# A change to a kernel

A Trainium2 kernel in Tile for eight cores. Each change is traced through the code before it is run; then its result is given, and at the end why.

## The inputs

From the reference program:

~~~python
D_MODEL = 1024
BATCH = 1
SEQ = 4096
DEPTH = 1
HEAD_DIM = 64
ATTN_WIDTH = D_MODEL // 2
N_ATTN_HEADS = ATTN_WIDTH // HEAD_DIM
SG_WIDTH = D_MODEL // 2
SG_GROUP_DIM = 64
N_SG_GROUPS = SG_WIDTH // SG_GROUP_DIM
SG_CHUNK = 128
MEM_WIDTH = D_MODEL // 2
N_MEM_HEADS = 4
MEM_HEAD_DIM = MEM_WIDTH // N_MEM_HEADS
N_MEM = 256
D_MIX = ATTN_WIDTH + SG_WIDTH + MEM_WIDTH
IN_WIDTHS = (ATTN_WIDTH, ATTN_WIDTH, ATTN_WIDTH, ATTN_WIDTH,
             2 * SG_WIDTH, SG_WIDTH,
             MEM_WIDTH, MEM_WIDTH)
IN_WIDTH = sum(IN_WIDTHS)
DILATED_CONFIGS = ((128, 1), (512, 4), (2048, 16))
BAND_BLOCK = 64
N_REL_BUCKETS = 32
REL_MAX_DISTANCE = 1024
EPS = 1e-6
NEG_BIG = -1e30
kernel_name = "hybrid_dilated_sgu_memory_layer"
_first_inputs = setup_float32
_narrow_inputs = setup_float32
~~~

The reference program's inputs, by name, type and shape, before any split over the cores:

~~~text
x: bfloat16 [1, 4096, 1024]
mem: bfloat16 [1, 256, 1024]
norm_g: bfloat16 [1, 1024]
mem_norm_g: bfloat16 [1, 1024]
w_in: bfloat16 [1, 1024, 4608]
sg_ln_g: bfloat16 [1, 512]
sg_ln_b: bfloat16 [1, 512]
sg_w: bfloat16 [1, 8, 128, 128]
sg_b: bfloat16 [1, 8, 128]
w_mem_kv: bfloat16 [1, 1024, 1024]
w_out: bfloat16 [1, 1536, 1024]
rel_bias: bfloat16 [32, 8]
final_norm_g: bfloat16 [1024]
~~~

## The kernel

This version passes the check below.

~~~python
import math
from contextlib import ExitStack
import ml_dtypes
import numpy as np
import concourse.bass as bass
from concourse import mybir
from concourse.libnrt import PhysicalAddress, get_dma_mask_from_physical, logical_to_physical_core_id
F32 = mybir.dt.float32
BF = mybir.dt.bfloat16
ACT = mybir.ActivationFunctionType
ALU = mybir.AluOpType
AX = mybir.AxisListType
BIG = 1.0e30
BRK = -1.0
GROUPS = [list(range(8))]
CFG = ((1, 1, 32), (4, 4, 8), (16, 16, 2))
def input_shard_spec():
    all8 = ("core_a", "core_b", "hbm")
    return {"rel_bias": (None, all8), "w_mem_kv": (None, None, all8)}
def _bucket(rel):
    half, max_exact = 16, 8
    ret = (rel > 0).astype(np.int32) * half
    n = np.abs(rel)
    large = max_exact + (np.log(np.maximum(n, 1).astype(np.float32) / max_exact)
                         / math.log(1024 / max_exact) * (half - max_exact)).astype(np.int32)
    large = np.minimum(large, half - 1)
    return (ret + np.where(n < max_exact, n, large)).astype(np.int32)
def _onehot():
    oh = np.zeros((32, 3 * 129), np.float32)
    rel = np.arange(129) - 64
    for c, (d, _, _) in enumerate(CFG):
        b = _bucket(rel * d)
        oh[b, c * 129 + np.arange(129)] = 1.0
    return oh
def kernel(tc, ins, outs):
    ET = mybir.EngineType
    with tc.manual_schedule(engines={ET.PE, ET.DVE, ET.Activation, ET.SP, ET.Pool}):
        _body(tc, ins, outs)
def send_rows(tc, ogs, prepare):
    nc = tc.nc
    full = list(ogs)
    with tc.collective(replica_groups=GROUPS, shared_outs=full, sems=len(ogs), alternate_barrier_sems=True) as cc:
        cc.wait_entry_barrier(synchronizes=full)
        ob = prepare()
        for part in range(len(ogs)):
            for arm in tc.SwitchCoreId([mybir.EngineType.Pool], n=512):
                base = arm.logical - arm.logical % 8
                def phys(r):
                    return logical_to_physical_core_id(base + r, arm.node_id_4, trn_type="TRN2")
                masks = [get_dma_mask_from_physical(phys(r), phys(0)) for r in range(8)]
                r = arm.logical % 8
                dst = PhysicalAddress.from_phys(phys(0))
                if part == 0:
                    w = 1024 // len(ogs)
                    for h in range(len(ogs)):
                        cc.remote_dma(ogs[h][:, r, :], ob[:, w * h:w * h + w], remote_sem=cc.sems[h], pid=dst.pnc,
                                      routing_id=arm.pa.rid, dma_engine_mask=masks[r])
                if r == 0:
                    cc.wait_inc(cc.sems[part], sum(bin(m).count("1") for m in masks), acquire=[full[part]])
def _body(tc, ins, outs):
    nc = tc.nc
    x, mem, w_in = ins["x"], ins["mem"], ins["w_in"]
    out = outs[0]
    with ExitStack() as st:
        E = st.enter_context
        cst = E(tc.tile_pool(name="cst", bufs=1))
        wp = E(tc.tile_pool(name="wp", bufs=5))
        wop = E(tc.tile_pool(name="wop", bufs=3))
        wk = E(tc.tile_pool(name="wk", bufs=2))
        w1 = E(tc.tile_pool(name="w1", bufs=1))
        wk3 = E(tc.tile_pool(name="wk3", bufs=2))
        wk4 = E(tc.tile_pool(name="wk4", bufs=4))
        pj = E(tc.tile_pool(name="pj", bufs=2, space=bass.MemoryType.PSUM))
        ps = E(tc.tile_pool(name="ps", bufs=3, space=bass.MemoryType.PSUM))
        wk8 = E(tc.tile_pool(name="wk8", bufs=7))
        pt = E(tc.tile_pool(name="pt", bufs=2, space=bass.MemoryType.PSUM))
        po = E(tc.tile_pool(name="po", bufs=1, space=bass.MemoryType.PSUM))
        dr = E(tc.tile_pool(name="dr", bufs=1, space=bass.MemoryType.DRAM))
        eye = nc.inline_tensor(np.eye(128, dtype=np.float32).astype(ml_dtypes.bfloat16))
        oh_d = nc.inline_tensor(_onehot().astype(ml_dtypes.bfloat16))
        ident = cst.tile([128, 128], BF, name="ident")
        nc.scalar.dma_start(out=ident[:], in_=eye[:])
        gT = cst.tile([128, 8], BF, name="gT")
        nc.scalar.dma_start(out=gT[:], in_=ins["norm_g"][0].rearrange("(k p) -> p k", p=128))
        oh = w1.tile([32, 387], BF, name="z")
        nc.scalar.dma_start(out=oh[:], in_=oh_d[:])
        rb = cst.tile([32, 1], BF, name="rb")
        nc.scalar.dma_start(out=rb[:], in_=ins["rel_bias"][:, :])
        mhalf = cst.tile([128, 4], F32, name="mhalf")
        nc.gpsimd.memset(mhalf[:], -0.5)
        pid = nc.sync.partition_id()
        xt = []
        for t in range(4):
            xx = cst.tile([128, 1024], BF, name=f"x{t}")
            nc.sync.dma_start(out=xx[:], in_=x[0, bass.ds(pid * 128 + 1024 * t, 128), :])
            xt.append(xx)
        def wload(c0):
            w = wp.tile([128, 8, 512], BF, name="w")
            nc.sync.dma_start(out=w[:], in_=w_in[0, :, c0:c0 + 512].rearrange("(k p) n -> p k n", p=128))
            return w
        wq = wload(0)
        wk_ = wload(512)
        wv = wload(1024)
        bB1 = wp.tile([128, 4096], BF, name="w")
        sv = bB1[:, 0:2048].rearrange("p (s t e) -> p s t e", s=8, t=4)
        memx = bB1[:, 2048:4096].rearrange("p (m d) -> p m d", m=2)
        sq = wop.tile([64, 8, 512], BF, name="wo")
        sk = wop.tile([64, 8, 512], BF, name="wo")
        bB2 = wop.tile([128, 4096], BF, name="wo")
        hmT = bB2[:, 0:2048].rearrange("p (k m) -> p k m", k=8)
        wm = bB2[:, 2048:3072].rearrange("p (k n) -> p k n", k=8)
        sgw = bB2[:, 3072:4096].rearrange("p (g q) -> p g q", g=8)
        mgT = cst.tile([128, 8], BF, name="mgT")
        nc.sync.dma_start(out=mgT[:], in_=ins["mem_norm_g"][0].rearrange("(k p) -> p k", p=128))
        nc.sync.dma_start(out=memx, in_=mem[0].rearrange("(m p) d -> p m d", p=128))
        nc.sync.dma_start(out=wm, in_=ins["w_mem_kv"][0].rearrange("(k p) n -> p k n", p=128))
        nc.sync.dma_start(out=sgw, in_=ins["sg_w"][0].rearrange("g p q -> p g q"))
        wvv = wload(2560)
        sgb = cst.tile([128, 8], BF, name="sgb")
        nc.sync.dma_start(out=sgb[:], in_=ins["sg_b"][0].rearrange("g p -> p g"))
        lng = cst.tile([128, 512], BF, name="lng")
        lnb = cst.tile([128, 512], BF, name="lnb")
        nc.sync.dma_start(out=lng[:], in_=ins["sg_ln_g"][0:1, :].to_broadcast([128, 512]))
        nc.sync.dma_start(out=lnb[:], in_=ins["sg_ln_b"][0:1, :].to_broadcast([128, 512]))
        def rstd_of(ssq, n, scale, name):
            v = wk.tile([128, n], F32, name=name + "v")
            nc.vector.tensor_scalar(v[:], ssq, scale, 1e-6, ALU.mult, ALU.add)
            r = wk.tile([128, n], F32, name=name + "r")
            nc.gpsimd.tensor_tensor(r[:], v[:], mhalf[:, 0:n], ALU.pow)
            return r
        hT = cst.tile([128, 8, 512], BF, name="hT")
        xr = []
        ssqs = []
        for t in range(4):
            junk = w1.tile([128, 1024], BF, name="junk")
            ssq = wk4.tile([128, 1], F32, name="ssq")
            nc.scalar.activation(junk[:], xt[t][:], ACT.Square, accum_out=ssq[:])
            ssqs.append(ssq)
        def x_rstd(t):
            v = wk4.tile([128, 1], F32, name="xrv")
            nc.vector.tensor_scalar(v[:], ssqs[t][:], 1.0 / 1024, 1e-6, ALU.mult, ALU.add)
            r = wk4.tile([128, 1], F32, name="xrr")
            nc.gpsimd.tensor_tensor(r[:], v[:], mhalf[:, 0:1], ALU.pow)
            xr.append(r)
        tps = {}
        def x_scale(t):
            xs = wk.tile([128, 1024], BF, name="xs")
            nc.vector.tensor_scalar(xs[:], xt[t][:], xr[t][:], None, ALU.mult)
            tp = pt.tile([128, 8, 128], BF, name="pt")
            for k in range(8):
                nc.tensor.transpose(tp[:, k, :], xs[:, 128 * k:128 * k + 128], ident[:])
            tps[t] = tp
        def x_out(t):
            nc.vector.tensor_tensor(hT[:, :, 128 * t:128 * t + 128], tps[t][:],
                                    gT[:].unsqueeze(2).to_broadcast([128, 8, 128]), ALU.mult)
        rbB = wk.tile([32, 128], BF, name="at")
        nc.vector.memset(rbB[:], -1.0)
        gy = cst.tile([128, 8, 512], BF, name="gy")
        vt = gy[:].rearrange("p a b -> p (a b)").bitcast(F32)[:, 0:1152].rearrange("p (c t) -> p c t", c=3)
        nc.gpsimd.memset(vt, BIG)
        V1 = cst.tile([128, 33, 1, 65], BF, name="V1")
        V4 = cst.tile([128, 9, 4, 65], BF, name="V4")
        V16 = cst.tile([128, 3, 16, 65], BF, name="V16")
        Vs = (V1, V4, V16)
        vm = cst.tile([128, 2, 4, 129], BF, name="vm")
        pL = [cst.tile([128, 4, 256], BF, name=f"pL{i}") for i in range(2)]
        def pool_init():
            for V in Vs:
                nc.gpsimd.memset(V[:, :, :, 64:65], 2.0)
                nc.gpsimd.memset(V[0:64, 0, :, 0:64], 0.0)
            for V, m in ((V1, 32), (V4, 8), (V16, 2)):
                nc.gpsimd.memset(V[64:128, m, :, :], 0.0)
            nc.gpsimd.memset(vm[:, :, :, 128:129], 2.0)
            for p in pL:
                nc.gpsimd.memset(p[:, :, 0:64], 0.0)
        x_rstd(0)
        x_rstd(1)
        x_scale(0)
        x_rstd(2)
        x_scale(1)
        x_out(0)
        x_rstd(3)
        x_scale(2)
        x_out(1)
        x_scale(3)
        x_out(2)
        x_out(3)
        pool_init()
        nc.vector.tensor_scalar(rbB[:], rbB[:], rb[:], None, ALU.mult)
        acc = ps.tile([128, 512], F32, name="S")
        nc.tensor.matmul(acc[:, 0:387], rbB[:], oh[:], start=True, stop=True)
        nc.vector.tensor_copy(vt[:, :, 0:129], acc[:, 0:387].rearrange("p (c t) -> p c t", c=3))
        vtd = dr.tile([128 * 1152], F32, name="vtd")
        nc.sync.dma_start(out=vtd[:].rearrange("(p f) -> p f", p=128), in_=vt.rearrange("p c t -> p (c t)"))
        Bt = cst.tile([128, 3, 256], F32, name="Bt")
        for c in range(3):
            a = vtd[384 * c:384 * c + 127 * 1151 + 256]
            src = bass.AP(tensor=a.tensor, offset=a.offset, ap=[[1151, 128], [1, 256]])
            nc.sync.dma_start(out=Bt[:, c, :], in_=src)
        QK2 = cst.tile([128, 2, 4, 8, 128], BF, name="QKT")
        nc.gpsimd.memset(QK2[64:128], 0.0)
        QKT = QK2[0:64]
        V_d = dr.tile([4096, 64], BF, name="V_d")
        mssq = wk.tile([128, 2], F32, name="mssq")
        mxs = {}
        def m_scale(m):
            xs = wk.tile([128, 1024], BF, name="xs")
            nc.vector.tensor_scalar(xs[:], memx[:, m, :], mr[:, m:m + 1], None, ALU.mult)
            mxs[m] = xs
        def m_out(m):
            tp = pt.tile([128, 8, 128], BF, name="pt")
            for k in range(8):
                nc.tensor.transpose(tp[:, k, :], mxs[m][:, 128 * k:128 * k + 128], ident[:])
            nc.vector.tensor_tensor(hmT[:, :, 128 * m:128 * m + 128], tp[:],
                                    mgT[:].unsqueeze(2).to_broadcast([128, 8, 128]), ALU.mult)
        sgT = bB1[:, 2048:3072].rearrange("p (g q) -> p g q", g=8)
        for a, w in ((0, wq), (1, wk_)):
            for b in range(4):
                if a == 1 and b == 0:
                    for m in range(2):
                        junk = w1.tile([128, 1024], BF, name="junk")
                        nc.scalar.activation(junk[:], memx[:, m, :], ACT.Square, accum_out=mssq[:, m:m + 1])
                    mr = rstd_of(mssq[:], 2, 1.0 / 1024, "mr")
                if a == 1 and 1 <= b <= 2:
                    m_scale(b - 1)
                if a == 1 and b >= 2:
                    m_out(b - 2)
                acc = pj.tile([128, 512], F32, name="pj")
                for k in range(8):
                    nc.tensor.matmul(acc[:], w[:, k, 128 * b:128 * b + 128], hT[:, k, :], start=(k == 0), stop=(k == 7))
                sc = -0.125 if a == 0 else 1.0
                nc.scalar.mul((sq, sk)[a][:, 2 * b, :], acc[0:64, :], sc)
                nc.vector.tensor_scalar((sq, sk)[a][:, 2 * b + 1, :], acc[64:128, :], sc, None, ALU.mult)
        with tc.collective(replica_groups=GROUPS, shared_outs=[QKT], sems=1) as cc:
            inc = 0
            for a, src in ((0, sq), (1, sk)):
                inc += cc.remote_dma_broadcast_einops(
                    QKT[:, a], src[:].rearrange("e s (t i) -> e s t i", t=4),
                    remote_sem=cc.sems[0], rearrange="R e S t i -> S e t R i")
            cc.wait_inc(cc.sems[0], inc, acquire=[QKT])
        QTf = QK2[:, 0].rearrange("e t r i -> e (t r i)")
        KTf = QK2[:, 1].rearrange("e t r i -> e (t r i)")
        for t in range(4):
            acc = pj.tile([128, 512], F32, name="pj")
            for k in range(8):
                nc.tensor.matmul(acc[:], hT[:, k, 128 * t:128 * t + 128], wv[:, k, :], start=(k == 0), stop=(k == 7))
            if t == 1:
                tp = pt.tile([128, 8, 128], BF, name="pt")
                for g in range(8):
                    nc.tensor.transpose(tp[:, g, :], sgw[:, g, :], ident[:])
                nc.vector.tensor_copy(sgT, tp[:])
            eng = nc.scalar.copy if t % 2 else nc.vector.tensor_copy
            eng(sv[:, :, t, :], acc[:].rearrange("p (s e) -> p s e", s=8))
        with tc.collective(replica_groups=GROUPS, shared_outs=[V_d[:]], sems=1) as cc:
            inc = cc.remote_dma_broadcast_einops(
                V_d[:].rearrange("(t r p) e -> t r p e", t=4, r=8), sv,
                remote_sem=cc.sems[0], rearrange="R p S t e -> S t R p e")
            cc.wait_inc(cc.sems[0], inc, acquire=[V_d[:]])
        acc = pj.tile([128, 512], F32, name="pj")
        for k in range(8):
            nc.tensor.matmul(acc[:, 0:256], wm[:, k, :], hmT[:, k, :], start=(k == 0), stop=(k == 7))
        kvs = wk.tile([128, 256], BF, name="at")
        nc.scalar.copy(kvs[:], acc[:, 0:256])
        kvT = cst.tile([128, 8, 256], BF, name="kvT")
        with tc.collective(replica_groups=GROUPS, shared_outs=[kvT[:]], sems=1) as cc:
            inc = cc.remote_dma_broadcast_einops(kvT[:], kvs[:], remote_sem=cc.sems[0], repeat="R p m -> S p R m")
            cc.wait_inc(cc.sems[0], inc, acquire=[kvT[:]])
        def proj_half(w, t, acc, half):
            for k in range(4 * half, 4 * half + 4):
                nc.tensor.matmul(acc[:], hT[:, k, 128 * t:128 * t + 128], w[:, k, :], start=(k == 0), stop=(k == 7))
        def proj(w, t):
            acc = pj.tile([128, 512], F32, name="pj")
            proj_half(w, t, acc, 0)
            proj_half(w, t, acc, 1)
            return acc
        ya = [cst.tile([128, 8, 64], BF, name=f"ya{t}") for t in range(4)]
        ym = [gy[:, t, :] for t in range(4)]
        ys = [cst.tile([128, 512], BF, name=f"ys{t}") for t in range(4)]
        ga = [gy[:, 4 + t, :] for t in range(4)]
        wu = wload(2048)
        def mixing(t, vh, u):
            acc = pj.tile([128, 512], F32, name="pj")
            for g in range(8):
                nc.tensor.matmul(acc[:, 64 * g:64 * g + 64], sgT[:, g, :], vh[:, 64 * g:64 * g + 64], start=True, stop=True)
            mx = wk.tile([128, 8, 64], F32, name="tf")
            nc.vector.tensor_tensor(mx[:], acc[:].rearrange("p (g e) -> p g e", g=8), sgb[:].unsqueeze(2).to_broadcast([128, 8, 64]), ALU.add)
            nc.vector.scalar_tensor_tensor(ys[t][:], mx[:].rearrange("p g e -> p (g e)"), 0.5, u[:], ALU.mult, ALU.mult)
        def vv_unit(t):
            vv = wk.tile([128, 512], BF, name="yg")
            nc.scalar.activation(vv[:], proj(wvv, t)[:], ACT.Gelu_apprx_tanh)
            bs = wk.tile([128, 6], F32, name="bs")
            nc.vector.bn_stats(bs[:], vv[:])
            mv = wk.tile([128, 2], F32, name="mv")
            nc.vector.bn_aggr(mv[:], bs[:])
            r = rstd_of(mv[:, 1:2], 1, 1.0, "lr")
            vh = wk.tile([128, 512], BF, name="mpT")
            nc.vector.tensor_scalar(vh[:], vv[:], mv[:, 0:1], r[:], ALU.subtract, ALU.mult)
            nc.vector.tensor_tensor(vh[:], vh[:], lng[:], ALU.mult)
            nc.vector.tensor_tensor(vh[:], vh[:], lnb[:], ALU.add)
            return vh
        def u_unit(t):
            u = wk.tile([128, 512], BF, name="mp")
            nc.scalar.activation(u[:], proj(wu, t)[:], ACT.Gelu_apprx_tanh)
            return u
        vh0 = vv_unit(0)
        vh1 = vv_unit(1)
        wqm = wload(3584)
        wgm = wload(4096)
        for q, (m, p0) in enumerate(((0, 64), (1, 0), (1, 64), (2, 0))):
            nc.sync.dma_start(out=V16[p0:p0 + 64, m, :, 0:64], in_=V_d[1024 * q:1024 * q + 1024].rearrange("(p r) e -> p r e", r=16))
        v4 = V_d[:].rearrange("(m h p r) e -> h r p m e", m=8, h=2, r=4)
        for r4 in range(4):
            nc.sync.dma_start(out=V4[64:128, 0:8, r4, 0:64], in_=v4[0, r4])
            nc.sync.dma_start(out=V4[0:64, 1:9, r4, 0:64], in_=v4[1, r4])
        v1 = V_d[:].rearrange("(m h p) e -> h p m e", h=2, p=64)
        nc.sync.dma_start(out=V1[64:128, 0:32, 0, 0:64], in_=v1[0])
        nc.sync.dma_start(out=V1[0:64, 1:33, 0, 0:64], in_=v1[1])
        u = u_unit(0)
        mixing(0, vh0, u)
        vh2 = vv_unit(2)
        u = u_unit(1)
        mixing(1, vh1, u)
        vh3 = vv_unit(3)
        u = u_unit(2)
        mixing(2, vh2, u)
        u3 = u_unit(3)
        qmT = cst.tile([128, 4, 512], BF, name="qmT")
        def gate_unit(w, t, dst, mul=False):
            acc = pj.tile([128, 512], F32, name="pj")
            proj_half(w, t, acc, 0)
            yield 1.05
            proj_half(w, t, acc, 1)
            th = wk.tile([128, 512], F32, name="tf")
            nc.scalar.activation(th[:], acc[:], ACT.Tanh, scale=0.5)
            yield 1.05
            if mul:
                gb = wk.tile([128, 512], BF, name="yg")
                nc.vector.scalar_tensor_tensor(gb[:], th[:], 1.0, acc[:], ALU.add, ALU.mult)
                nc.gpsimd.tensor_tensor(dst[:], gb[:], dst[:], ALU.mult)
            else:
                nc.vector.scalar_tensor_tensor(dst[:], th[:], 1.0, acc[:], ALU.add, ALU.mult)
            gated.add(id(dst))
        gated = set()
        def qm_unit(h):
            acc = pj.tile([128, 512], F32, name="pj")
            for k in range(8):
                nc.tensor.matmul(acc[:], wqm[:, k, 128 * h:128 * h + 128], hT[:, k, :], start=(k == 0), stop=(k == 7))
                if k == 3:
                    yield 1.05
            nc.scalar.mul(qmT[:, h, :], acc[:], -(128.0 ** -0.5))
            yield 1.05
        def mem_kv_unit():
            tp = pt.tile([128, 8, 128], BF, name="pt")
            for h in range(4):
                for m in range(2):
                    nc.tensor.transpose(tp[:, 4 * m + h, :], kvT[:, 4 + h, 128 * m:128 * m + 128], ident[:])
            for m in range(2):
                nc.vector.tensor_copy(vm[:, m, :, 0:128], tp[:, 4 * m:4 * m + 4, :])
            yield 0.6
        mem_p, mem_pT = {}, {}
        def mem_S(u):
            t, h2 = u // 2, u % 2
            S = ps.tile([128, 2, 256], F32, name="S")
            for hh in range(2):
                h = 2 * h2 + hh
                nc.tensor.matmul(S[:, hh, :], qmT[:, h, 128 * t:128 * t + 128], kvT[:, h, :], start=True, stop=True)
            mt = wk.tile([128, 2], F32, name="mmt")
            nc.vector.tensor_reduce(mt[:], S[:], AX.X, ALU.min)
            p = wk.tile([128, 2, 256], BF, name="mp")
            for hh in range(2):
                nc.scalar.activation(p[:, hh, :], S[:, hh, :], ACT.Exp, bias=mt[:, hh:hh + 1], scale=-1.0)
            mem_p[u] = p
        def mem_T(u):
            p = mem_p.pop(u)
            T = pt.tile([128, 4, 128], BF, name="pt")
            for hh in range(2):
                for m in range(2):
                    nc.tensor.transpose(T[:, 2 * hh + m, :], p[:, hh, 128 * m:128 * m + 128], ident[:])
            pT = wk.tile([128, 4, 128], BF, name="mpT")
            nc.scalar.copy(pT[:], T[:])
            mem_pT[u] = pT
        def mem_O(u):
            t, h2 = u // 2, u % 2
            pT = mem_pT.pop(u)
            o = po.tile([128, 2, 129], F32, name="o")
            for hh in range(2):
                h = 2 * h2 + hh
                for m in range(2):
                    nc.tensor.matmul(o[:, hh, :], pT[:, 2 * hh + m, :], vm[:, m, h, :], start=(m == 0), stop=(m == 1))
            assert id(ym[t]) in gated
            rl = wk.tile([128, 2], F32, name="rl")
            nc.vector.reciprocal(rl[:], o[:, :, 128])
            for hh in range(2):
                h = 2 * h2 + hh
                sl = ym[t][:, 128 * h:128 * h + 128]
                nc.vector.scalar_tensor_tensor(sl, o[:, hh, 0:128], rl[:, hh:hh + 1], sl, ALU.mult, ALU.mult)
        wo = []
        def wo_load(k3):
            w = wop.tile([128, 4, 1024], BF, name="wo")
            nc.sync.dma_start(out=w[:], in_=ins["w_out"][0, 512 * k3:512 * k3 + 512, :].rearrange("(k p) n -> p k n", p=128))
            wo.append(w)
        def filler():
            mixing(3, vh3, u3)
            yield 0.3
            wgs = wload(3072)
            wga = wload(1536)
            for k3 in range(3):
                wo_load(k3)
            yield from qm_unit(0)
            yield from mem_kv_unit()
            for h in range(1, 4):
                yield from qm_unit(h)
            for t in range(3):
                yield from gate_unit(wgm, t, ym[t])
                yield from gate_unit(wgs, t, ys[t], mul=True)
                if t == 0:
                    yield from gate_unit(wga, 0, ga[0])
            yield from gate_unit(wgm, 3, ym[3])
            while 0 not in merged or merged[0] > now[0] - 2:
                yield None
            yield from gateB(0)
            yield from trA(0)
            yield from trB(0)
            accs[0] = [pj.tile([128, 512], F32, name="pj")[:] for _ in range(2)]
            for n in range(2):
                for k in range(12):
                    nc.tensor.matmul(accs[0][n], yTs[0][:, k, :], wo[k // 4][:, k % 4, 512 * n:512 * n + 512], start=(k == 0), stop=(k == 11))
                    if k % 4 == 3:
                        yield 1.05
                        if k == 11:
                            z_add(0, n)
            yield BRK
            yield from norm(0)
            yield from gate_unit(wgs, 3, ys[3], mul=True)
            scale(0)
            yield BRK
            yield from gate_unit(wga, 1, ga[1])
            apply(0)
            yield BRK
            for t in range(2, 4):
                yield from gate_unit(wga, t, ga[t])
            while 1 not in merged or merged[1] > now[0] - 2:
                yield None
            yield from gateB(1)
            yield from trA(1)
            yield from trB(1)
            yield from mmA(1)
            yield from mmB(1)
        mem_at = {}
        w = {}
        yTs, accs, ygs, zs, obs = {}, {}, {}, {}, {}
        def trA(t):
            yT = wk.tile([128, 12, 128], BF, name="yT")
            yTs[t] = yT
            for b, src in ((1, ys[t]), (2, ym[t])):
                tp = pt.tile([128, 4, 128], BF, name="pt")
                for k in range(4):
                    nc.tensor.transpose(tp[:, k, :], src[:, 128 * k:128 * k + 128], ident[:])
                nc.scalar.copy(yT[:, 4 * b:4 * b + 4, :], tp[:])
                yield 0.3
            yield BRK
        def mmA(t):
            if t % 2:
                accs[t] = [pj.tile([128, 512], F32, name="pj")[:] for _ in range(2)]
            else:
                accs[t] = [ps.tile([128, 2, 256], F32, name="S")[:].rearrange("p a b -> p (a b)") for _ in range(2)]
            for n in range(2):
                for k in range(4, 12):
                    nc.tensor.matmul(accs[t][n], yTs[t][:, k, :], wo[k // 4][:, k % 4, 512 * n:512 * n + 512], start=(k == 4), stop=False)
                    if k == 7:
                        yield 1.05
                yield 1.05
        def gateB(t):
            yg = wk.tile([128, 512], BF, name="yg")
            nc.vector.tensor_tensor(yg[:], ya[t][:].rearrange("p r e -> p (r e)"), ga[t][:], ALU.mult)
            ygs[t] = yg
            yield BRK
        def trB(t):
            tp = pt.tile([128, 4, 128], BF, name="pt")
            for k in range(4):
                nc.tensor.transpose(tp[:, k, :], ygs[t][:, 128 * k:128 * k + 128], ident[:])
            nc.scalar.copy(yTs[t][:, 0:4, :], tp[:])
            yield 0.3
            yield BRK
        def mmB(t):
            yT, acc = yTs[t], accs[t]
            for n in range(2):
                sl = slice(512 * n, 512 * n + 512)
                for k in range(4):
                    nc.tensor.matmul(acc[n], yT[:, k, :], wo[0][:, k, sl], start=False, stop=(k == 3))
                yield 1.05
                z_add(t, n)
        def z_add(t, n):
            if n == 0:
                if t % 2:
                    z = hT[:, 0:4, :].rearrange("p a b -> p (a b)").bitcast(F32)
                else:
                    z = w1.tile([128, 1024], F32, name="z")[:]
                zs[t] = (z, wk4.tile([128, 2], F32, name="ssq2"))
            sl = slice(512 * n, 512 * n + 512)
            nc.vector.tensor_tensor(zs[t][0][:, sl], accs[t][n], xt[t][:, sl], ALU.add)
        def norm(t):
            z, ssq = zs[t]
            junk = w1.tile([128, 1024], BF, name="junk")
            for n in range(2):
                sl = slice(512 * n, 512 * n + 512)
                nc.scalar.activation(junk[:, sl], z[:, sl], ACT.Square, scale=1.0 / 32, accum_out=ssq[:, n:n + 1])
            yield BRK
        def scale(t):
            z, ssq = zs[t]
            v = wk.tile([128, 1], F32, name="frv")
            nc.vector.scalar_tensor_tensor(v[:], ssq[:, 0:1], 1e-6, ssq[:, 1:2], ALU.add, ALU.add)
            r = wk.tile([128, 1], F32, name="frr")
            nc.gpsimd.tensor_tensor(r[:], v[:], mhalf[:, 0:1], ALU.pow)
            obs[t] = (wk.tile([128, 1024], BF, name="xs"), r)
        def apply(t):
            ob, r = obs[t]
            z, ssq = zs[t]
            w = 256 if t == 3 else 512
            for n in range(1024 // w):
                sl = slice(w * n, w * n + w)
                nc.vector.scalar_tensor_tensor(ob[:, sl], z[:, sl], r[:], fg[:, sl], ALU.mult, ALU.mult)
        def send(t):
            ogs = [wp.tile([128, 8, 512], BF, name="w")[:] for _ in range(2)]
            np_ = 2
            if t == 3:
                np_ = 4
                ogs = [o.rearrange("p r c -> p (r c)").rearrange("p (h r c) -> p h r c", h=2, r=8)[:, h] for o in ogs for h in range(2)]
            w = 1024 // np_
            if t < 3:
                send_rows(tc, ogs, lambda: obs[t][0])
            else:
                def prepare():
                    scale(3)
                    apply(3)
                    return obs[3][0]
                send_rows(tc, ogs, prepare)
            def store():
                with tc.If(pid == 0):
                    for n in range(np_):
                        nc.sync.dma_start(out=out[0, 1024 * t:1024 * t + 1024, w * n:w * n + w].rearrange("(r p) c -> p r c", p=128), in_=ogs[n])
            events.setdefault(now[0] + 3, []).append(store)
        OD = dr.tile([2, 4096, 34], F32, name="OD")
        Ls = {}
        nl = [0]
        def att_S(c, tiles):
            d, R, NM = CFG[c]
            kind = [(64 if n == 0 else 0, 192 if n == NM - 1 else 256) for r, n in tiles]
            if c == 0:
                t, j0 = tiles[0][1] // 8, tiles[0][1] % 8
                if j0 == 0:
                    Ls[t] = wk.tile([128, 3, 8, 34], F32, name="L")
                os_ = Ls[t][:, 0, j0:j0 + 4, :]
            else:
                os_ = wk8.tile([128, 4, 34], F32, name="os")[:]
            mt = os_[:, :, 33]
            if all(k[0] for k in kind) or all(k[1] == 192 for k in kind):
                p = pL[nl[0] % 2]
                nl[0] += 1
            else:
                p = wk3.tile([128, 4, 256], BF, name="p")
                if kind[0][0]:
                    nc.gpsimd.memset(p[:, 0, 0:64], 0.0)
                if kind[3][1] == 192:
                    nc.gpsimd.memset(p[:, 3, 192:256], 0.0)
            Ss = []
            for h in range(2):
                S = ps.tile([128, 2, 256], F32, name="S")
                Ss.append(S)
                for ii in range(2):
                    r, n = tiles[2 * h + ii]
                    lo, hi = kind[2 * h + ii]
                    q0 = r + d * 128 * n
                    k0 = r + d * (128 * n - 64 + lo)
                    nk = hi - lo
                    nc.tensor.matmul(S[:, ii, lo:hi], QTf[:, q0:q0 + 127 * d + 1:d], KTf[:, k0:k0 + (nk - 1) * d + 1:d], start=True, stop=True)
            for h in range(2):
                s2 = wk4.tile([128, 2, 256], F32, name="s2")
                for ii in range(2):
                    i = 2 * h + ii
                    lo, hi = kind[i]
                    nc.vector.tensor_tensor_reduce(s2[:, ii, lo:hi], Ss[h][:, ii, lo:hi], Bt[:, c, lo:hi], 1.0, 3.0e38, ALU.add, ALU.min, mt[:, i:i + 1])
                    nc.scalar.activation(p[:, i, lo:hi], s2[:, ii, lo:hi], ACT.Exp, bias=mt[:, i:i + 1], scale=-1.0)
            return c, tiles, kind, os_, p
        def att_T(stt):
            c, tiles, kind, os_, p = stt
            T = pt.tile([128, 4, 2, 128], BF, name="pt")
            pT = wk3.tile([128, 4, 2, 128], BF, name="pT")
            for i in range(4):
                lo, hi = kind[i]
                nc.tensor.transpose(T[:, i, 0, :], p[:, i, 0:128], ident[:])
                nc.tensor.transpose(T[:, i, 1, :], p[:, i, 128:256], ident[:])
            nc.vector.tensor_copy(pT[:], T[:])
            return c, tiles, kind, os_, pT
        def att_O(stt):
            c, tiles, kind, os_, pT = stt
            d, R, NM = CFG[c]
            V = Vs[c]
            o = po.tile([128, 4, 65], F32, name="o")
            for i, (r, n) in enumerate(tiles):
                nc.tensor.matmul(o[:, i, :], pT[:, i, 0, :], V[:, n, r, :], start=True, stop=False)
                nc.tensor.matmul(o[:, i, :], pT[:, i, 1, :], V[:, n + 1, r, :], start=False, stop=True)
            nc.scalar.copy(os_[:, :, 0:32].bitcast(BF), o[:, :, 0:64])
            nc.scalar.copy(os_[:, :, 32:33], o[:, :, 64:65])
            if d > 1:
                r0, n0 = tiles[0]
                base = d * 128 * n0
                dst = OD[c - 1, base:base + 128 * d, :].rearrange("(p r) e -> p r e", r=d)[:, r0:r0 + 4, :]
                nc.sync.dma_start(out=dst, in_=os_)
        def merge_load(t):
            for c in (2, 1):
                nc.sync.dma_start(out=Ls[t][:, c], in_=OD[c - 1, 1024 * t:1024 * t + 1024].rearrange("(j p) e -> p j e", p=128))
        def merge(t):
            L = Ls.pop(t)
            lv, tv = L[:, :, :, 32], L[:, :, :, 33]
            ve = nc.vector if t >= 2 else nc.gpsimd
            M = wk.tile([128, 8], F32, name="M")
            nc.vector.tensor_reduce(M[:], tv.rearrange("p c j -> p j c"), AX.X, ALU.min)
            f = wk.tile([128, 3, 8], F32, name="f")
            ve.tensor_tensor(f[:], M[:].unsqueeze(1).to_broadcast([128, 3, 8]), tv, ALU.subtract)
            nc.scalar.activation(f[:], f[:], ACT.Exp)
            yield
            fl = wk.tile([128, 3, 8], F32, name="fl")
            ve.tensor_tensor(fl[:], f[:], lv, ALU.mult)
            ls = wk.tile([128, 8], F32, name="ls")
            ve.tensor_tensor(ls[:], fl[:, 0], fl[:, 1], ALU.add)
            ve.tensor_tensor(ls[:], ls[:], fl[:, 2], ALU.add)
            yield
            nc.vector.reciprocal(ls[:], ls[:])
            ve.tensor_tensor(f[:], f[:], ls[:].unsqueeze(1).to_broadcast([128, 3, 8]), ALU.mult)
            fo = w1.tile([128, 3, 8, 64], BF, name="fo")
            at = wk.tile([128, 8, 64], BF, name="at")
            ve.tensor_tensor(fo[:], L[:, :, :, 0:32].bitcast(BF), f[:].unsqueeze(3).to_broadcast([128, 3, 8, 64]), ALU.mult)
            ve.tensor_tensor(fo[:, 0], fo[:, 0], fo[:, 1], ALU.add)
            ve.tensor_tensor(at[:], fo[:, 0], fo[:, 2], ALU.add)
            with tc.collective(replica_groups=GROUPS, shared_outs=[ya[t][:]], sems=1) as cc:
                inc = cc.remote_dma_broadcast_einops(ya[t][:], at[:], remote_sem=cc.sems[0], rearrange="R p S e -> S p R e")
                cc.wait_inc(cc.sems[0], inc, acquire=[ya[t][:]])
        sched = []
        for t in range(4):
            if t % 2 == 0:
                sched += [(2, [(4 * g + i, t // 2) for i in range(4)], None) for g in range(4)]
            sched += [(1, [(i, 2 * t + g) for i in range(4)], (t, g - 2)) for g in range(2)]
            sched += [(0, [(0, 8 * t + 4 * g + i) for i in range(4)], (t, g)) for g in range(2)]
        fg = cst.tile([128, 1024], BF, name="fg")
        nc.sync.dma_start(out=fg[:], in_=ins["final_norm_g"][:].unsqueeze(0).to_broadcast([128, 1024]))
        merged = {}
        now = [0]
        fill = filler()
        credit = [0.0]
        def run_fill(budget, tail=False):
            credit[0] += budget
            while credit[0] > 0:
                c = next(fill, None)
                if c == BRK:
                    if not tail:
                        break
                    continue
                if c is None:
                    credit[0] = min(credit[0], 0.0)
                    break
                credit[0] -= c
        def right_edges():
            for p in pL:
                nc.gpsimd.memset(p[:, :, 192:256], 0.0)
        events = {8: [right_edges]}
        pend_T = pend_O = None
        n = len(sched)
        PER = 1.8
        def after_O(i, mg):
            if mg is None:
                return
            t, g = mg
            if g == -1:
                merge_load(t)
            elif g == 1 and t < 3:
                def mm():
                    m = merge(t)
                    next(m)
                    yield
                    next(m)
                    yield
                    for _ in m:
                        pass
                    merged[t] = now[0]
                m = mm()
                for k in range(1, 4):
                    events.setdefault(i + k, []).append(lambda: next(m, None))
        for i in range(n):
            now[0] = i
            c, tiles, mg = sched[i]
            cur = att_S(c, tiles) + (mg,)
            for ev in events.pop(i, ()):
                ev()
            run_fill(PER / 2)
            nxt = None
            if i - 3 in mem_at:
                mem_O(mem_at[i - 3])
            u = len(mem_at)
            if u < 8 and id(ym[u // 2]) in gated and i - 1 not in mem_at:
                mem_at[i] = u
                mem_S(mem_at[i])
            if pend_T is not None:
                nxt = att_T(pend_T[:5]) + (pend_T[5],)
            if i - 1 in mem_at:
                mem_T(mem_at[i - 1])
            run_fill(PER / 2)
            if pend_O is not None:
                att_O(pend_O[:5])
                after_O(i, pend_O[5])
            pend_O, pend_T = nxt, cur
        def flush(i):
            for k in sorted(events):
                if k <= i:
                    for ev in events.pop(k):
                        ev()
        def run(*gens):
            for g in gens:
                for _ in g:
                    pass
        now[0] = n
        run_fill(0.6, True)
        last = att_T(pend_T[:5])
        run_fill(0.6, True)
        att_O(pend_O[:5])
        after_O(n, pend_O[5])
        run_fill(0.8, True)
        att_O(last)
        for _ in fill:
            pass
        assert len(mem_at) == 8
        for i in range(n, n + 3):
            if i - 3 in mem_at:
                mem_O(mem_at[i - 3])
            if i - 1 in mem_at:
                mem_T(mem_at[i - 1])
        flush(n + 2)
        m3 = merge(3)
        run(m3, gateB(2), trA(2), norm(1))
        scale(1)
        apply(1)
        send(0)
        run(mmA(2))
        send(1)
        flush(n + 3)
        run(trB(2), mmB(2), norm(2), gateB(3), trA(3))
        scale(2)
        apply(2)
        send(2)
        run(mmA(3), trB(3), mmB(3), norm(3))
        send(3)
        flush(n + 100)
~~~

## The check

Each version is built for the chip and then run in the instruction-level simulator with its race detector on. The run must end, and the outputs must be finite and agree with the reference within bounds. A version can fail by a data race, a semaphore race, a deadlock, NaN or inf, wrong values, a read of memory that it has not written, or a refusal by the build. The simulator fills memory that was never written with NaN and refuses most reads of bytes that still belong to an earlier tile. Tile gives a tile its slot at its first write; tiles of one tag take their slots in the order in which the code first writes them, while other ready work may be reordered; a deadlock over slots is found when the kernel is built. The race detector takes semaphore waits and drains, with what follows from them, as order. Queue order serves between TensorE's matmuls and transposes, except in the row-tile case below; on another engine it does not order a compute instruction's write after an earlier compute instruction's read, whatever the distance. It also counts as data races, when nothing orders them, two engines on one PSUM bank and 32-partition quadrant, reads included; two matmuls from different row tiles of one tiling mode into one bank and quadrant; and two Pool instructions in which different Q7 cores both read or both write the same 16 partitions, the cores being counted from each operand's start partition. A wait on an engine's compute instruction covers its earlier compute instructions. Most reads of SBUF or PSUM bytes last written under another tensor's name are refused, padding included.

## Change 1, to the kernel above

~~~diff
--- before.py
+++ after.py
@@ -82,6 +82,8 @@
         nc.scalar.dma_start(out=ident[:], in_=eye[:])
         gT = cst.tile([128, 8], BF, name="gT")
         nc.scalar.dma_start(out=gT[:], in_=ins["norm_g"][0].rearrange("(k p) -> p k", p=128))
+        gF = cst.tile([128, 8], F32, name="gF")
+        nc.vector.tensor_copy(gF[:], gT[:])
         oh = w1.tile([32, 387], BF, name="z")
         nc.scalar.dma_start(out=oh[:], in_=oh_d[:])
         rb = cst.tile([32, 1], BF, name="rb")
@@ -132,9 +134,12 @@
         xr = []
         ssqs = []
         for t in range(4):
-            junk = w1.tile([128, 1024], BF, name="junk")
+            junk = w1.tile([128, 1024], BF, name="z" if t == 1 else "junk")
             ssq = wk4.tile([128, 1], F32, name="ssq")
-            nc.scalar.activation(junk[:], xt[t][:], ACT.Square, accum_out=ssq[:])
+            if t == 1:
+                nc.vector.tensor_tensor_reduce(junk[:], xt[t][:], xt[t][:], 1.0, 0.0, ALU.mult, ALU.add, ssq[:])
+            else:
+                nc.scalar.activation(junk[:], xt[t][:], ACT.Square, accum_out=ssq[:])
             ssqs.append(ssq)
         def x_rstd(t):
             v = wk4.tile([128, 1], F32, name="xrv")
@@ -151,8 +156,11 @@
                 nc.tensor.transpose(tp[:, k, :], xs[:, 128 * k:128 * k + 128], ident[:])
             tps[t] = tp
         def x_out(t):
-            nc.vector.tensor_tensor(hT[:, :, 128 * t:128 * t + 128], tps[t][:],
-                                    gT[:].unsqueeze(2).to_broadcast([128, 8, 128]), ALU.mult)
+            kd = (8, 6, 5, 4)[t]
+            nc.vector.tensor_tensor(hT[:, 0:kd, 128 * t:128 * t + 128], tps[t][:, 0:kd, :],
+                                    gT[:, 0:kd].unsqueeze(2).to_broadcast([128, kd, 128]), ALU.mult)
+            for k in range(kd, 8):
+                nc.scalar.mul(hT[:, k, 128 * t:128 * t + 128], tps[t][:, k, :], gF[:, k:k + 1])
         rbB = wk.tile([32, 128], BF, name="at")
         nc.vector.memset(rbB[:], -1.0)
         gy = cst.tile([128, 8, 512], BF, name="gy")
@@ -256,6 +264,8 @@
                 V_d[:].rearrange("(t r p) e -> t r p e", t=4, r=8), sv,
                 remote_sem=cc.sems[0], rearrange="R p S t e -> S t R p e")
             cc.wait_inc(cc.sems[0], inc, acquire=[V_d[:]])
+        warm = wk.tile([128, 4], F32, name="mmt")
+        nc.scalar.activation(warm[:], mhalf[:], ACT.Gelu_apprx_tanh)
         acc = pj.tile([128, 512], F32, name="pj")
         for k in range(8):
             nc.tensor.matmul(acc[:, 0:256], wm[:, k, :], hmT[:, k, :], start=(k == 0), stop=(k == 7))
@@ -269,7 +279,7 @@
             for k in range(4 * half, 4 * half + 4):
                 nc.tensor.matmul(acc[:], hT[:, k, 128 * t:128 * t + 128], w[:, k, :], start=(k == 0), stop=(k == 7))
         def proj(w, t):
-            acc = pj.tile([128, 512], F32, name="pj")
+            acc = ps.tile([128, 512], F32, name="S")
             proj_half(w, t, acc, 0)
             proj_half(w, t, acc, 1)
             return acc
@@ -364,8 +374,8 @@
             for hh in range(2):
                 h = 2 * h2 + hh
                 nc.tensor.matmul(S[:, hh, :], qmT[:, h, 128 * t:128 * t + 128], kvT[:, h, :], start=True, stop=True)
-            mt = wk.tile([128, 2], F32, name="mmt")
-            nc.vector.tensor_reduce(mt[:], S[:], AX.X, ALU.min)
+            mt = wk.tile([128, 4], F32, name="mmt")
+            nc.vector.tensor_reduce(mt[:, 0:2], S[:], AX.X, ALU.min)
             p = wk.tile([128, 2, 256], BF, name="mp")
             for hh in range(2):
                 nc.scalar.activation(p[:, hh, :], S[:, hh, :], ACT.Exp, bias=mt[:, hh:hh + 1], scale=-1.0)
@@ -412,39 +422,35 @@
                 yield from qm_unit(h)
             for t in range(3):
                 yield from gate_unit(wgm, t, ym[t])
-                yield from gate_unit(wgs, t, ys[t], mul=True)
+                if t < 2:
+                    yield from gate_unit(wgs, t, ys[t], mul=True)
                 if t == 0:
                     yield from gate_unit(wga, 0, ga[0])
-            yield from gate_unit(wgm, 3, ym[3])
+            yield from trA(0)
+            yield from mmA(0, pj)
             while 0 not in merged or merged[0] > now[0] - 2:
                 yield None
             yield from gateB(0)
-            yield from trA(0)
             yield from trB(0)
-            accs[0] = [pj.tile([128, 512], F32, name="pj")[:] for _ in range(2)]
-            for n in range(2):
-                for k in range(12):
-                    nc.tensor.matmul(accs[0][n], yTs[0][:, k, :], wo[k // 4][:, k % 4, 512 * n:512 * n + 512], start=(k == 0), stop=(k == 11))
-                    if k % 4 == 3:
-                        yield 1.05
-                        if k == 11:
-                            z_add(0, n)
+            yield from mmB(0)
             yield BRK
             yield from norm(0)
-            yield from gate_unit(wgs, 3, ys[3], mul=True)
+            yield from gate_unit(wgm, 3, ym[3])
             scale(0)
             yield BRK
-            yield from gate_unit(wga, 1, ga[1])
+            yield from gate_unit(wgs, 2, ys[2], mul=True)
             apply(0)
             yield BRK
-            for t in range(2, 4):
+            send(0)
+            yield from gate_unit(wgs, 3, ys[3], mul=True)
+            for t in range(1, 4):
                 yield from gate_unit(wga, t, ga[t])
             while 1 not in merged or merged[1] > now[0] - 2:
                 yield None
             yield from gateB(1)
             yield from trA(1)
             yield from trB(1)
-            yield from mmA(1)
+            yield from mmA(1, pj)
             yield from mmB(1)
         mem_at = {}
         w = {}
@@ -459,8 +465,8 @@
                 nc.scalar.copy(yT[:, 4 * b:4 * b + 4, :], tp[:])
                 yield 0.3
             yield BRK
-        def mmA(t):
-            if t % 2:
+        def mmA(t, pool):
+            if pool is pj:
                 accs[t] = [pj.tile([128, 512], F32, name="pj")[:] for _ in range(2)]
             else:
                 accs[t] = [ps.tile([128, 2, 256], F32, name="S")[:].rearrange("p a b -> p (a b)") for _ in range(2)]
@@ -539,7 +545,7 @@
                 with tc.If(pid == 0):
                     for n in range(np_):
                         nc.sync.dma_start(out=out[0, 1024 * t:1024 * t + 1024, w * n:w * n + w].rearrange("(r p) c -> p r c", p=128), in_=ogs[n])
-            events.setdefault(now[0] + 3, []).append(store)
+            events.setdefault(now[0] + 2, []).append(store)
         OD = dr.tile([2, 4096, 34], F32, name="OD")
         Ls = {}
         nl = [0]
@@ -613,7 +619,7 @@
         def merge(t):
             L = Ls.pop(t)
             lv, tv = L[:, :, :, 32], L[:, :, :, 33]
-            ve = nc.vector if t >= 2 else nc.gpsimd
+            ve = nc.vector if t == 3 else nc.gpsimd
             M = wk.tile([128, 8], F32, name="M")
             nc.vector.tensor_reduce(M[:], tv.rearrange("p c j -> p j c"), AX.X, ALU.min)
             f = wk.tile([128, 3, 8], F32, name="f")
@@ -718,35 +724,42 @@
             for g in gens:
                 for _ in g:
                     pass
-        now[0] = n
-        run_fill(0.6, True)
-        last = att_T(pend_T[:5])
-        run_fill(0.6, True)
-        att_O(pend_O[:5])
-        after_O(n, pend_O[5])
-        run_fill(0.8, True)
-        att_O(last)
-        for _ in fill:
-            pass
-        assert len(mem_at) == 8
-        for i in range(n, n + 3):
+        def late_mem(i):
             if i - 3 in mem_at:
                 mem_O(mem_at[i - 3])
             if i - 1 in mem_at:
                 mem_T(mem_at[i - 1])
+        assert len(mem_at) == 8
+        now[0] = n
+        run_fill(1.0, True)
+        late_mem(n)
+        last = att_T(pend_T[:5])
+        run_fill(1.0, True)
+        att_O(pend_O[:5])
+        after_O(n, pend_O[5])
+        flush(n)
+        run_fill(1.6, True)
+        late_mem(n + 1)
+        att_O(last)
+        m3 = merge(3)
+        next(m3)
+        now[0] = n + 4
+        run_fill(2.0, True)
+        late_mem(n + 2)
+        run(trA(2), m3, fill)
         flush(n + 2)
-        m3 = merge(3)
-        run(m3, gateB(2), trA(2), norm(1))
+        run(norm(1), gateB(2))
         scale(1)
         apply(1)
-        send(0)
-        run(mmA(2))
+        run(mmA(2, ps))
         send(1)
-        flush(n + 3)
-        run(trB(2), mmB(2), norm(2), gateB(3), trA(3))
+        run(trB(2), mmB(2), norm(2), trA(3))
+        flush(n + 6)
         scale(2)
         apply(2)
+        run(gateB(3))
         send(2)
-        run(mmA(3), trB(3), mmB(3), norm(3))
+        run(mmA(3, pj), trB(3), mmB(3), norm(3))
+        flush(n + 6)
         send(3)
         flush(n + 100)
~~~

### Trace

1. Hunks, in order.
 - `gF`: new cst tile [128,8] F32, copied from `gT` on VectorE.
 - Square loop: for t == 1, `junk` takes tag `z` of pool `w1` (bufs=1), written by a VectorE `tensor_tensor_reduce`.
 - `x_out`: columns split between VectorE and ScalarE.
 - `warm`: [128,4] F32 under tag `mmt`; `mt` is widened to match.
 - `proj`: accumulator moves from `pj` to `ps` tag `S`.
 - Filler: `trA(0)`, `mmA(0, pj)` and `send(0)` move earlier; gates reordered; `mmA` takes a pool.
 - Store offset 3 becomes 2; `merge(2)` goes to Pool; the tail is rewritten.

2. `gF`: its only input is `gT`, filled by DMA just before. All 1024 elements are written under its own name before the `nc.scalar.mul` reads. As a [128,1] F32 scalar it is legal.

3. Tag `z`: who holds the single slot when `junk` of t = 1 is first written? `oh = w1.tile([32, 387], BF, name="z")` is first written by `nc.scalar.dma_start(out=oh[:], in_=oh_d[:])`, earlier in the code, so `oh` owns the slot. Its only reader is `nc.tensor.matmul(acc[:, 0:387], rbB[:], oh[:], ...)`, far below, after `pool_init()`. The write to `junk` must therefore wait until that matmul has finished.

4. What does that matmul wait for? It reads `rbB`, whose last writer is `nc.vector.tensor_scalar(rbB[:], rbB[:], rb[:], None, ALU.mult)`, on VectorE, written after every `x_scale` and `x_out`. The new `nc.vector.tensor_tensor_reduce(junk[:], xt[t][:], ...)` is on VectorE too, and stands above it. The kernel body runs under `tc.manual_schedule(engines={ET.PE, ET.DVE, ET.Activation, ET.SP, ET.Pool})`, which names all five engines, so the printed order should be the queue order. The Trainium skill's PSUM page states that the VectorE queue is strict FIFO. The chain is: reduce of t = 1 waits for the release of `oh`; `oh` waits for the matmul; the matmul waits for the `rbB` multiply; that multiply sits behind the reduce. This is a cycle.

5. Is there a second arm through TensorE? Before the `oh` matmul, TensorE must run the transposes of `x_scale(1)`, whose `xs` needs `xr[1]`, from `ssqs[1]`, the output of the blocked reduce. So even an early `rbB` multiply would leave the matmul behind transposes that need the reduce. Does the old code have this? There the squares all used tag `junk`, and the next `z` tile came only at `z_add(0, 0)`, after the matmul. The cycle is new. It would open only if both VectorE and TensorE were reordered, which the manual schedule speaks against.

6. `x_out`: `tps[t]` is [128,8,128] BF, 2048 bytes, one bank. Can VectorE and ScalarE read it at once? The counts are kd = 8, 6, 5, 4, so t = 0 has no ScalarE part. For t = 1 to 3, both accesses are to one tile, and Tile orders two engines on one bank of a tensor. The pieces kd..7 complete the eight columns.

7. `proj` under `S`: [128,512] F32 fills 2048 bytes, as [128,2,256] does; three slots, each released by the Gelu. The `mmt` shapes agree at four columns; `mt[:, 0:2]` is written and only columns 0 and 1 are read.

8. `trA(0)` now precedes the wait on `merged[0]`: are `mem_O(0)` and `mem_O(1)` emitted first? Costs before `ym[0]` is gated: 0.3 + 2.1 + 0.6 + 6.3 + 2.1 = 11.4. With 0.9 per half, half 13 resumes, the first half of i = 6. `mem_S(0)` is at 6 and `mem_S(1)` at 8, with the outputs at 9 and 11. Five more gates cost 10.5, giving 21.9, so `trA(0)` starts at half 25, i = 12. That follows 11, and the values are final.

9. `wgm3` is gated at about i = 17. Units 4 and 5 are at 14 and 16, 6 and 7 at 18 and 20, so `assert len(mem_at) == 8` holds. `mmA(0, pj)` holds both `pj` slots until `mmB(0)`; no printed step between them takes a `pj` tile, since attention uses `ps`.

10. `send(0)` at about i = 19 takes `wp` slots after `wu` and `wqm`, both finished reading. Its store is at 21, inside the loop. `send(1)` has its store at n + 6, flushed before `send(2)`; `send(2)`'s store is flushed before `send(3)`. Slots recycled by sends 2 and 3 have their stores in the code already.

11. Tail: `trA(2)` takes its `yT` slot after `trA(1)`. Two slots suffice, because `yTs[0]` is done at `mmB(0)`, and `trA(3)` follows `mmB(2)`. `flush(n)` finishes `merge(2)` before `gateB(2)`.

12. Ranking: the filler and tail places close by count. The slot cycle on `z` comes at the start of the kernel, does not depend on timing, and stands on any schedule that keeps the written engine order. A deadlock over slots is found when the kernel is built. The remaining doubt is whether the builder could move the `rbB` multiply and the matmul ahead of the reduce. The forecast is a deadlock.

Verdict before the run: it deadlocks (chance of passing: 14 in 100).

### Result

The version deadlocked.

~~~text
concourse.bass_interp.DeadlockException: Deadlock detected!
Tile z_185 (needed by I-187, InstCustomDveAnt from kernel.py::140) is waiting for a slot of tag 'z' (without tag= or offset=, a tile's tag is its name) of pool 'w1' (bufs=1); all of that tag's slots are held by z_142.
If the tiles on a line above must be live at the same time, raise bufs= for their tag or give some of them another tag.
Core 0, ins I-190, InstActivation from kernel.py::142 deadlocked waiting for instruction I-187, InstCustomDveAnt from kernel.py::140 to start in instruction I-190
Core 0, ins I-193, InstActivation from kernel.py::142 deadlocked waiting for instruction I-190, InstActivation from kernel.py::142 to start in instruction I-193
Core 0, ins I-195, InstMemset from kernel.py::165 deadlocked waiting for instruction I-187, InstCustomDveAnt from kernel.py::140 to start in instruction I-195
Core 0, ins I-205, InstTensorScalarPtr from kernel.py::146 deadlocked waiting for instruction I-195, InstMemset from kernel.py::165 to start in instruction I-205
Core 0, ins I-207, InstTensorTensor from kernel.py::148 deadlocked waiting for instruction I-205, InstTensorScalarPtr from kernel.py::146 to complete in instruction I-207
Core 0, ins I-209, InstTensorScalarPtr from kernel.py::146 deadlocked waiting for instruction I-187, InstCustomDveAnt from kernel.py::140 to complete in instruction I-209
Core 0, ins I-209, InstTensorScalarPtr from kernel.py::146 deadlocked waiting for instruction I-205, InstTensorScalarPtr from kernel.py::146 to start in instruction I-209
Core 0, ins I-211, InstTensorTensor from kernel.py::148 deadlocked waiting for instruction I-209, InstTensorScalarPtr from kernel.py::146 to complete in instruction I-211
Core 0, ins I-211, InstTensorTensor from kernel.py::148 deadlocked waiting for instruction I-207, InstTensorTensor from kernel.py::148 to start in instruction I-211
Core 0, ins I-213, InstTensorScalarPtr from kernel.py::1
~~~

## Trying a fix

Steps 3 to 5 found it: `z_142` is `oh`, and `z_185` is the square's `junk` needed by I-187, the VectorE reduce at line 140. Its scratch needs a slot with no earlier holder. Tag `fo` of `w1` has one and stays separate from ScalarE's `junk`.

~~~diff
--- before.py
+++ after.py
@@ -135,5 +135,5 @@
         ssqs = []
         for t in range(4):
-            junk = w1.tile([128, 1024], BF, name="z" if t == 1 else "junk")
+            junk = w1.tile([128, 1024], BF, name="fo" if t == 1 else "junk")
             ssq = wk4.tile([128, 1], F32, name="ssq")
             if t == 1:
~~~

The first `fo` tile of `merge` comes long after the reduce, so the slot is free at once, and `oh` keeps `z` until its matmul. The scratch takes 2048 of the slot's 3072 bytes, so space does not grow, and `merge` writes all of `fo` before reading it. The risk is a second fault in the moved filler and tail, where a recount finds the mem outputs before `trA(0)` and stores before slot reuse. Chance of passing: 83 in 100.

The patched version passed the check.

The pass confirms that the reduce can start and that the filler and tail hold in the simulator; the patched version was not run on a chip, and the moved hunks were not tested one by one. The patch cures the fault and gives up no part of the change. "Its scratch needs a slot with no earlier holder" is too strict: an earlier holder released without the reduce would do, as `junk`'s is.

## Why change 1 failed

The rule comes from the pool: with `bufs=1` a tag's next tile gets the slot only when the earlier tile has had its last use, so that use must not depend on the new tile's first write. Before the change the squares used only `junk`, and the next `z` tile after `oh` came in `z_add`, long after the `oh` matmul, which protected these lines.

On a chip. The build stops while the instructions are being ordered, so no program exists and nothing reaches a chip.

The trace in hindsight. The forecast was right. Steps 3 and 4 decided it, and step 5 added the TensorE arm. Step 8's sum recounts: 0.3 + 2.1 + 0.6 + 6.3 + 2.1 = 11.4, then 10.5 more gives 21.9. Step 4's "should be the queue order" was an inference about `manual_schedule`; the message has the VectorE memset wait for the reduce to start, which fits the printed order. The filler and tail, steps 8 to 11, are in the patched version unchanged, and its pass answers them for the simulator.

To carry over. When scratch is moved to a tag of a pool with one buffer, find the tag's current holder and its last reader, and check that neither that reader nor its inputs are queued behind, or computed from, the new tile's first write.
